# A change to a kernel

A Trainium2 kernel in Tile. Each change is traced through the code before it is run; then its result is given, and at the end why.

## The inputs

From the reference program:

~~~python
D_MODEL = 4096
BATCH = 1
SEQ = 256
DEPTH = 1
MIX_WIDTH = D_MODEL
CONV_WIDTH_CH = MIX_WIDTH // 2
ATTN_HEADS = 16
HEAD_DIM = 128
ATTN_WIDTH = ATTN_HEADS * HEAD_DIM
CONV_KERNEL = 31
DILATED_PATTERNS = ((128, 1), (512, 4), (2048, 16))
ATTN_BLOCK = 128
REL_BUCKETS = 32
REL_MAX_DISTANCE = 1024
NORM_EPS = 1e-6
LN_EPS = 1e-5
NEG_INF = -1e30
IN_SPLITS = (CONV_WIDTH_CH, CONV_WIDTH_CH, CONV_WIDTH_CH,
             ATTN_WIDTH, ATTN_WIDTH, ATTN_WIDTH, ATTN_WIDTH)
IN_WIDTH = sum(IN_SPLITS)
kernel_name = "hybrid_conformer_conv_dilated_window_attn_encoder"
_drawn_inputs = setup_inputs
def setup_inputs(seed: int = 0) -> dict:
    key = jax.random.key(seed)
    ks = jax.random.split(key, 12)
    f32 = jnp.float32
    x = jax.random.normal(ks[0], (BATCH, SEQ, D_MODEL), f32)
    norm_g = 1.0 + 0.02 * jax.random.normal(ks[1], (DEPTH, D_MODEL), f32)
    w_in = jax.random.normal(ks[2], (DEPTH, D_MODEL, IN_WIDTH), f32) * D_MODEL ** -0.5
    q_norm_g = 1.0 + 0.02 * jax.random.normal(ks[3], (DEPTH, HEAD_DIM), f32)
    k_norm_g = 1.0 + 0.02 * jax.random.normal(ks[4], (DEPTH, HEAD_DIM), f32)
    rel_bias = 0.5 * jax.random.normal(ks[5], (REL_BUCKETS, ATTN_HEADS), f32)
    conv_w = jax.random.normal(ks[6], (DEPTH, CONV_KERNEL, CONV_WIDTH_CH), f32) * CONV_KERNEL ** -0.5
    conv_b = 0.02 * jax.random.normal(ks[7], (DEPTH, CONV_WIDTH_CH), f32)
    conv_ln_g = 1.0 + 0.02 * jax.random.normal(ks[8], (DEPTH, CONV_WIDTH_CH), f32)
    conv_ln_b = 0.02 * jax.random.normal(ks[9], (DEPTH, CONV_WIDTH_CH), f32)
    w_out = jax.random.normal(ks[10], (DEPTH, MIX_WIDTH, D_MODEL), f32) * MIX_WIDTH ** -0.5
    return {"x": x, "norm_g": norm_g, "w_in": w_in, "q_norm_g": q_norm_g, "k_norm_g": k_norm_g,
            "rel_bias": rel_bias, "conv_w": conv_w, "conv_b": conv_b, "conv_ln_g": conv_ln_g,
            "conv_ln_b": conv_ln_b, "w_out": w_out}
def setup_inputs(seed=0):
    import zlib
    import numpy as np
    out = dict(_drawn_inputs(seed))
    spreads = {}
    factors = {'norm_g': 7.086,
     'q_norm_g': 8.0,
     'k_norm_g': 8.0,
     'conv_b': 5.978,
     'conv_ln_g': 8.0,
     'conv_ln_b': 8.0}
    for name, (base, spread) in spreads.items():
        noise = np.random.default_rng([zlib.crc32(name.encode()), seed]).standard_normal(out[name].shape)
        drawn = base * np.exp(spread * noise) if base else spread * noise
        out[name] = __import__('jax').numpy.asarray(drawn.astype(out[name].dtype))
    for name, factor in factors.items():
        out[name] = (out[name] * factor).astype(out[name].dtype)
    return out
~~~

## The kernel

This version passes the check below. Parts that the changes do not touch are left out, as marked.

~~~python
import math
from collections import deque
from contextlib import ExitStack
import numpy as np
import concourse.bass as bass
import concourse.tile as tile
from concourse import mybir
from concourse._compat import with_exitstack
F32 = mybir.dt.float32
F32R = mybir.dt.float32r
AF = mybir.ActivationFunctionType
ALU = mybir.AluOpType
AX = mybir.AxisListType
P = 128
S = 256
D = 4096
KT = D // P
NH = 16
DH = 128
CW = 2048
TAPS = 31
MID = TAPS // 2
NORM_EPS = 1e-6
LN_EPS = 1e-5
SCALE = DH ** -0.5
NEG = -1e30
RB = 32
NDEL = 2 * S
PRODUCT = 227
FILL, SAVED = ((0.97, 0.85), (1.0, 0.97)), (700, 1500)
RAW = 3
LANDING = 8500
# ... lines 33 to 35 left out
C4 = 16
# ... lines 37 to 60 left out
W_SLOTS, W_MORE = 4, 4
VECS = {"conv_b": 0, "ln_g": 16, "ln_b": 32, "q_g": 48, "k_g": 49}
def _relative():
    bucket, pattern = np.zeros(NDEL, np.int64), np.zeros(NDEL, np.float32)
    half, exact, dmax = RB // 2, RB // 4, 1024
    for m in range(NDEL):
        d = S - m
# ... lines 68 to 83 left out
class Lane:
    def __init__(self, width, engines=(0, 1)):
        self.gens = deque()
        self.width = width
        self.engines = engines
    def add(self, gen):
        self.gens.append(gen)
    def step(self, left, spend):
        spent = 0
        for gen in list(self.gens)[: self.width]:
            if any(left[i] <= 0 for i in self.engines):
                break
            try:
                cost = next(gen) or 0
            except StopIteration:
                self.gens.remove(gen)
                continue
            cost = cost if isinstance(cost, tuple) else (cost, 0)
            spend(*cost)
            spent += sum(cost)
        return spent
# ... lines 105 to 112 left out
    conv_w,
    bias_rows,
    y,
):
    nc = tc.nc
    xs = x[0].rearrange("(s p) d -> p s d", p=P)
    state = {"side": "side", "taps": True, "held": 0}
    const = ctx.enter_context(tc.tile_pool(name="const", bufs=1))
    sb = ctx.enter_context(tc.tile_pool(name="sb", bufs=1))
    ps = ctx.enter_context(tc.tile_pool(name="ps", bufs=1, space=bass.MemoryType.PSUM))
    def t4(name):
        return sb.tile([P, 4, 256], F32, tag="c4", bufs=C4, name=name)
    def t2(name):
        return sb.tile([P, 512], F32, tag="t2", bufs=5, name=name)
    def h2(name):
        return t2(name).rearrange("p (a b) -> p a b", a=2)
    def side(name):
        state["held"] += 1
        return ps.tile([P, 512], F32, tag=state["side"], bufs=4, name=name)
    ones = const.tile([P, P], F32, name="ones")
    nc.vector.memset(ones, 1.0 / CW)
    def rsqrt(src, shape, mul, eps, name, wait=True):
        n = int(np.prod(shape[1:]))
        tag, bufs = ("rs_small", 6) if n <= 32 else ("rs_big", 5)
        width = [P, S + 2] if tag == "rs_big" else shape
        v, r, t = (
            sb.tile(width, F32, tag=tag, bufs=bufs, name=name + i)[:, : shape[1]] for i in "vrt"
        )
        cost = 160 + n
        nc.vector.tensor_scalar(v, src, mul, eps, op0=ALU.mult, op1=ALU.add)
        yield cost
        if wait:
            yield from settled()
        nc.scalar.activation(r, v, AF.Sqrt)
        yield 0, 1400 + n
        if wait:
            yield from settled()
# ... lines 150 to 153 left out
        nc.vector.tensor_scalar(t, t, -0.5, 1.5, op0=ALU.mult, op1=ALU.add)
# ... lines 155 to 158 left out
    first_x = const.tile([P, KT + S], F32, name="first_x")
    g_cols = first_x[:, 0:KT]
    vec_cols = const.tile([P, 50], F32, name="vec_cols")
    def col(nm, i=0):
        return vec_cols[:, VECS[nm] + i : VECS[nm] + i + 1]
    n_pairs = KT // 2
    groups, n_in = GROUPS, N_IN
    NG = len(groups)
    left, now = [0, 0], [0]
    def spend(dve, act=0):
        left[0] -= dve
        left[1] -= act
    def landing(more=0):
        end = now[0] + LANDING + more
        while now[0] < end:
            yield
    def settled():
# ... lines 176 to 181 stand in the diff
        now[0] += ns
    raw_tiles = {}
    def load_pair(j, cuts=(0, 2048), between=None):
        g, jj = divmod(j, n_pairs)
        if g >= NG:
            return
        jj = ORDERS[g][jj]
        if groups[g][0] == "out":
            jj = (jj + n_pairs // 2) % n_pairs
        rt = sb.tile([P, 2048], F32, tag="raw", bufs=RAW, name=f"raw{j}")
# ... lines 192 to 197 left out
    def new_pair(j, nm):
        return [
            sb.tile([P, 2, S], F32R, tag=f"x{part}", bufs=n_pairs, name=f"{nm}{part}{j}")
# ... lines 201 to 204 left out
    def load_xT(k0, n, queue, tile_=None, at=0):
        t = t4(f"xT{k0}") if tile_ is None else tile_
        queue.dma_start(
            t[:, at : at + n, :].rearrange("p a b -> p (a b)"),
            x_cols[:, KT + S * k0 : KT + S * (k0 + n)],
# ... lines 210 to 214 left out
    def sum_squares():
        total = t4("squares")
        for i, k0 in enumerate(X_SQUARE.values()):
            t = t4(f"sq{k0}") if i else total
            if k0:
                nc.scalar.activation(t, x_tiles[k0], AF.Square)
            else:
                nc.scalar.activation(t[:, 0, :], xT[0], AF.Square)
                nc.scalar.activation(t[:, 1:, :], x_tiles[0][:, :3, :], AF.Square)
            spend(0, 1055)
            yield
            if i:
                nc.vector.tensor_add(total, total, t)
                spend(1225)
        total = flat(total)
        for n in (512, 256):
            nc.vector.tensor_add(total[:, :n], total[:, :n], total[:, n : 2 * n])
# ... lines 232 to 234 left out
        yield from finish_rstd(total[:, :S])
    def split_x(k):
# ... lines 237 to 241 left out
        nc.scalar.activation(h, src, AF.Copy, scale=g_cols[:, k : k + 1])
        nc.vector.scalar_tensor_tensor(
            l, src, g_cols[:, k : k + 1], h.bitcast(F32), op0=ALU.mult, op1=ALU.subtract
# ... lines 245 to 247 left out
    def split_xn(j):
        steps = 2 * j, 2 * j + 1
        for k in steps:
            nc.vector.scalar_tensor_tensor(
                xT[k], xT[k], g_cols[:, k : k + 1], state["rstd_row"], op0=ALU.mult, op1=ALU.mult
# ... lines 253 to 257 left out
        for i, k in enumerate(steps):
            nc.scalar.copy(h[:, i, :], xT[k])
# ... lines 260 to 277 left out
    def split_more(forced=False):
        for gen in list(split_gens)[: 2 if forced else N_SPLIT]:
            if left[0] <= 0 and not forced:
# ... lines 281 to 290 left out
    def block_sums(j, src_of, parts, out, name, small=False):
        a11, a21, a12, a22 = (by_block(src_of[2 * j + k])[:, s] for k in range(2) for s in range(2))
        t = t2(f"{name}_{j}")
# ... lines 294 to 302 left out
        if small:
            both = [sb.tile([P, 512], F32R, tag="toep", bufs=4, name=f"{name}p{j}{i}") for i in "hl"]
        else:
            both = sb.tile([P, 2, 512], F32R, tag="c4", bufs=C4, name=f"{name}p{j}")
            both = both[:, 0], both[:, 1]
        nc.scalar.copy(both[0], t)
# ... lines 309 to 316 left out
    def by_block(ap):
        if len(ap.shape) == 3:
            return ap.rearrange("p t (s a i) -> p (t s) a i", s=2, a=4)
        return ap.rearrange("p (s a i) -> p s a i", s=2, a=4) if len(ap.shape) == 2 else ap
    def finish_rstd(total):
        pm = side("rms")
        nc.tensor.matmul(pm[:, :S], ones, total, start=True, stop=True)
        for i in range(2):
            nc.tensor.matmul(
                pm[:, S + i : S + i + 1], total[:, P * i : P * i + P], ones[:, 0:1],
# ... lines 327 to 329 left out
        steps = rsqrt(pm[:, : S + 2], [P, S + 2], CW / D, NORM_EPS, "rx", wait=False)
        cost = next(steps)
        state["held"] -= 1
        yield cost
        r = yield from steps
        state["rstd_row"] = r[:, :S]
        state["rstd"] = [r[:, S + i : S + i + 1] for i in range(2)]
    gqk = const.tile([P, 1], F32, name="gqk")
    wT = const.tile([P, 16, TAPS], F32, name="wT")
    bias_dram = tc.dram_tile([NH, NDEL], F32, name="bias_dram")
    def setup_gen():
        for _ in range(8):
            yield
        nc.sync.dma_start(vec_cols, vecs)
# ... lines 344 to 350 stand in the diff
        for _ in range(4):
            yield
        nc.vector.tensor_add(tb[:, :NDEL], tb[:, :NDEL], tb[:, NDEL:])
        nc.sync.dma_start(bias_dram, tb[:, :NDEL])
        yield 600
    def woven(ap):
        return ap.rearrange("p (a b) -> p b a", a=2)
    def twice(ap):
        return bass.AP(tensor=ap.tensor, offset=ap.offset, ap=[ap.ap[0], [0, 2], *ap.ap[1:]])
    aT, cT, mixA = {}, {}, {}
# ... lines 361 to 367 left out
    def from_dram(ds, dsts, n):
        for d, dst in zip(ds, dsts):
            for b in range(4):
                nc.gpsimd.dma_start(
                    dst[32 * b : 32 * b + 32, :].rearrange("p (a n) -> p a n", a=4),
                    bass.AP(
                        tensor=d.tensor,
                        offset=d.offset + b * n,
                        ap=[[4 * n, 32], [P * n, 4], [1, n]],
                    ),
                )
    def through_dram(srcs, dsts, n, name, more=QUEUED):
        ds = to_dram(srcs, n, name)
        yield from landing(more - QUEUED)
        from_dram(ds, dsts, n)
        yield from landing(more)
    def flat(tile_):
        return tile_.rearrange("p a b -> p (a b)")
    def turn_blocks(tiles, name):
        out = []
        for i, tile_ in enumerate(tiles):
            tmp = flat(t4(f"{name}{i}"))
            view = tmp.rearrange("p (b t s i) -> p s t b i", b=4, t=4, s=2)
            for s in range(2):
                nc.vector.transpose(
                    view[:, s],
                    flat(tile_)[:, 512 * s : 512 * s + 512].rearrange(
                        "p (t b x) -> p t b x", t=4, b=4
                    ),
                )
                yield 700
            out.append(tmp)
        return out
    def turn_far(tiles, name):
# ... lines 402 to 408 stand in the diff
            AF.Copy, **scale,
        )
        return t
    def far_view(tile_):
        return flat(tile_).rearrange("p (a t s i) -> p (t s) a i", a=4, t=4, s=2)
    def turned(tile_):
        v = far_view(tile_)
        return [v[:, 2 * t : 2 * t + 2] for t in range(4)]
    a_dram = {}
    def glu_post(cb, a):
# ... lines 419 to 421 left out
        yield from landing()
        conv_ready[cb] = True
    def fetch_gen(cb):
        while cb not in conv_ready:
            yield
        far = t4(f"far_a{cb}")
        from_dram(a_dram[cb], [flat(far)], 256)
        yield from landing()
        aT[cb] = near(far, f"a{cb}")
        yield 0, 1150
    taps, made = deque(), deque()
    cps = deque((const.tile([P, 4, S], F32, name=f"cp{i}"), 0) for i in range(2))
    def conv_range(k):
        return k - MID, max(0, MID - k), min(S, S + MID - k)
    def conv_products(cb):
        while cb not in cT:
            yield
        a = aT[cb]
        while taps and taps[-1][0] == cb:
            if not cps or cps[0][1] > now[0]:
                yield
                continue
            _, k = taps.pop()
            cp, _ = cps.popleft()
            sh, lo, hi = conv_range(k)
            for t in range(4):
                nc.scalar.activation(
                    cp[:, t, lo:hi], a[:, t, lo + sh : hi + sh], AF.Copy,
                    scale=wT[:, 4 * cb + t, k : k + 1],
                )
                if t == 3:
                    made.append((k, cp, now[0] + SETTLED))
# ... lines 454 to 456 left out
    def add_by_transfer():
        if state["taps"] or not made or max(made[0][2], conv["until"]) > now[0]:
# ... lines 459 to 461 left out
        nc.gpsimd.dma_start(conv["sum"][:, :, lo:hi], cp[:, :, lo:hi], accum_op=ALU.add)
        conv["until"] = now[0] + LANDING + QUEUED
        cps.append((cp, conv["until"]))
        conv["n"] -= 1
    conv_first = {}
    def center_gen(cb):
        while cb not in aT:
            yield
        a = aT[cb]
        c = t4(f"cT{cb}")
        for t in range(4):
            ch = 4 * cb + t
            nc.scalar.activation(
                c[:, t, :], a[:, t, :], AF.Identity, bias=col("conv_b", ch),
                scale=wT[:, ch, MID : MID + 1],
            )
            if t % 2:
# ... lines 479 to 484 stand in the diff
        a = aT[cb]
        cT[cb] = c = conv["sum"] = conv_first[cb]
        order = sorted((k for k in range(TAPS) if k != MID), key=lambda k: abs(k - MID))
        taps.extend((cb, k) for k in order)
        conv["n"] = len(order)
        while conv["n"] or conv["until"] > now[0]:
            if left[0] <= 0 or conv["until"] > now[0]:
                yield
            elif state["taps"] and made and made[0][2] <= now[0]:
# ... lines 494 to 496 left out
                cps.append((cp, now[0] + SETTLED))
                conv["n"] -= 1
                yield 1225
            elif taps and left[0] > (0 if state["taps"] else 400):
# ... lines 501 to 503 left out
                for t in range(4):
                    nc.vector.scalar_tensor_tensor(
                        c[:, t, lo:hi], a[:, t, lo + sh : hi + sh],
                        wT[:, 4 * cb + t, k : k + 1], c[:, t, lo:hi],
                        op0=ALU.mult, op1=ALU.add,
                    )
                    yield 470
            else:
                yield
            if conv["n"] == 6 and cb < 3 and cb + 1 not in fetched:
# ... lines 514 to 519 stand in the diff
        return bass.AP(tensor=ap.tensor, offset=ap.offset, ap=[ap.ap[0], [0, 4], [1, S]])
    def channel_mean(srcs, name, tot=None):
        tot = t4(name + "tot") if tot is None else tot
        for i, src in enumerate(srcs[1:]):
            nc.vector.tensor_add(tot, srcs[0] if i == 0 else tot, src)
            yield 1220
        flat = tot.rearrange("p a b -> p (a b)")
        for n in (512, 256):
            nc.vector.tensor_add(flat[:, :n], flat[:, :n], flat[:, n : 2 * n])
            yield 160 + n
        tot = flat[:, :S]
        yield from settled()
        while not state["side"]:
# ... lines 533 to 539 stand in the diff
        while 3 not in conv_done:
            yield
        pm = yield from channel_mean([cT[cb] for cb in range(4)], "mu")
        mu = sb.tile([P, S + 2], F32, tag="rs_big", bufs=5, name="mu")[:, :S]
        nc.scalar.copy(mu, pm[:, :S])
        state["held"] -= 1
        yield 0, 400
        yield from settled()
        for cb in range(4):
# ... lines 549 to 567 stand in the diff
        yield from settled()
        for cb in range(4):
            for t in range(4):
                ch = 4 * cb + t
                while left[1] <= 0:
                    yield
                nc.scalar.activation(
                    cT[cb][:, t, :], cT[cb][:, t, :], AF.Silu,
                    bias=col("ln_b", ch), scale=col("ln_g", ch),
# ... lines 577 to 582 stand in the diff
        yield
# ... lines 584 to 601 stand in the diff
    def ag_post(hg, ag):
        yield
# ... lines 604 to 609 stand in the diff
        both = (qt[hg], kt[hg])
        for i, src in enumerate(both):
            v = src.rearrange("p a b -> p (a b)")
            for n in range(8):
                while left[1] <= 0:
                    yield
                junk = sb.tile([P, DH], F32, tag="junk", bufs=1, name=f"sq{hg}_{i}_{n}")
                nc.scalar.activation(
                    junk, v[:, DH * n : DH * n + DH], AF.Square,
                    accum_out=st[:, 8 * i + n : 8 * i + n + 1],
# ... lines 620 to 622 left out
        yield from settled()
        r = yield from rsqrt(st, [P, 16], 1.0 / DH, NORM_EPS, f"rqk{hg}")
        yield from settled()
        for i, src in enumerate(both):
            v = src.rearrange("p a b -> p (a b)")
            for n in range(8):
                while left[1] <= 0:
                    yield
                w_ = v[:, DH * n : DH * n + DH]
                nc.scalar.activation(
                    w_, w_, AF.Copy, scale=r[:, 8 * i + n : 8 * i + n + 1]
                )
                if n % 2:
# ... lines 636 to 644 stand in the diff
        while hg not in qk_ready:
            yield
        T = sb.tile([P, 512], F32, tag="toep", bufs=4, name=f"T{h}")
        nc.sync.dma_start(
            T[:, :384],
            bass.AP(
                tensor=bias_dram.tensor,
                offset=bias_dram.offset + h * NDEL + 1,
                ap=[[1, P], [1, 384]],
            ),
        )
# ... lines 656 to 696 stand in the diff
            pr.rearrange("p (c b x) -> p c b x", c=4, b=4),
# ... lines 698 to 716 stand in the diff
    progress = {"in": -1}
    mx = {}
    def mix_split_gen():
        waiting, later, done = list(ORDERS[N_IN]), [], 0
        while waiting or later:
            ready = [j for j in waiting if 2 * j in mix_ready and 2 * j + 1 in mix_ready]
            if not ready or progress["in"] < done + 3:
                if later:
                    j = later.pop(0)
# ... lines 726 to 728 left out
                continue
            j = ready[0]
            waiting.remove(j)
            done += 2
            h, l = new_pair(j, "m")
            nc.scalar.copy(by_block(h), mix_pairs[j])
            yield 0, 620
            nc.vector.tensor_sub(by_block(l), mix_pairs[j], by_block(h).bitcast(F32))
            for i in range(2):
                mh[2 * j + i], ml[2 * j + i] = h[:, i, :], l[:, i, :]
            yield 690
            if j in FUSED[N_IN]:
# ... lines 741 to 750 stand in the diff
        conv_lane.add(conv_gen(cb))
        center_lane.add(center_gen(cb))
        cp_lane.add(conv_products(cb))
    ln_lane.add(ln_gen())
# ... lines 755 to 761 stand in the diff
        credit(more)
        if left[0] > 0:
            split_more()
        for lane in lanes:
            lane.step(left, spend)
        add_by_transfer()
        for _ in range(0 if split_gens else 8):
            if not conv_lane.step(left, spend):
                break
        for _ in range(2):
            if left[1] > CP_MIN and state["taps"] and not split_gens:
                cp_lane.step(left, spend)
        for i in range(2):
            left[i] = min(left[i], SAVED[i])
    def more_rows():
        if split_gens:
            split_more(True)
        else:
            pump(PRODUCT)
    def busy():
        return head_lane.gens or gate_lane.gens
# ... lines 783 to 790 left out
    def half_tile(g, e):
        kind, idx = groups[g][:2]
        tile_ = t4(f"{kind}{idx}_{e}")
        flat = tile_.rearrange("p a b -> p (a b)")
        return tile_, flat.rearrange("p (s c) -> p s c", s=2)
    def evacuate(g, e, accs):
        rstd = state["rstd"]
        if e == 1:
            pair, tile_ = state["sig"]
        else:
            tile_, pair = half_tile(g, e)
            state["sig"] = pair, tile_
        for s in range(2):
            t = pair[:, s, :]
            if e == 0:
                nc.scalar.activation(t, accs[s], AF.Sigmoid, scale=rstd[s])
            else:
                nc.vector.scalar_tensor_tensor(t, accs[s], rstd[s], t, op0=ALU.mult, op1=ALU.mult)
# ... lines 809 to 833 left out
            post(g, e, tile_, pair)
    plain_tiles = {}
    def post(g, e, tile_, pair):
        kind, idx = groups[g][:2]
        if kind == "conv" and e == 1:
            post_lane.add(glu_post(idx, tile_))
        elif kind == "gate":
            post_lane.add(gate_post(2 * idx + e, tile_))
        elif kind == "agv" and e == 0:
# ... lines 843 to 848 stand in the diff
            kt[idx] = tile_
            post_lane.add(qk_norm(idx))
            for hh in range(4):
                head_lane.add(head_gen(idx, hh))
    more_tiles = {}
    accs = {}
    def products(n, e, part):
        g, k = divmod(n, KT)
        if k == 0 and part == 0:
            accs[(g, e)] = [
                ps.tile([P, 512], F32, tag="acc", bufs=4, name=f"acc{g}_{e}_{s}") for s in range(2)
# ... lines 860 to 862 left out
        wp = woven(stream.parts[key][part][:, 512 * e : 512 * e + 512])
        for s in range(2):
            a = accs[(g, e)][s]
            hs, ls = h[:, P * s : P * s + P], l[:, P * s : P * s + P]
            if part == 0:
                nc.tensor.matmul(a, hs, wp, start=k == 0, stop=False)
                nc.tensor.matmul(a, ls, wp, start=False, stop=False)
            else:
                nc.tensor.matmul(a, hs, wp, start=False, stop=k == KT - 1)
        credit(PRODUCT * (4 - 2 * part))
        if part == 1:
            if k == KT - 1:
                evacuate(g, e, accs.pop((g, e)))
# ... lines 876 to 878 left out
    class Stream:
        def __init__(self):
            self.held = {"ws": 0, "c4": 0}
# ... lines 882 to 885 left out
            for u in range(NG * n_pairs):
                g, slot = divmod(u, n_pairs)
                make = self.split_plain if g else self.split_one
                if ORDERS[g][slot] in FUSED[g]:
# ... lines 890 to 893 left out
        def room(self, n, more):
            held = self.held
            return held["ws"] + n <= W_SLOTS and held["c4"] + more <= self.more
        def tile(self, name, of, tag):
            self.held[tag] += 1
            self.tags.setdefault(of, []).append(tag)
            bufs, n = (W_SLOTS, 2048) if tag == "ws" else (C4, 1024)
            return sb.tile([P, n], F32R, tag=tag, bufs=bufs, name=name)
        def two(self, name, of):
            if self.room(0, 2):
                return [self.tile(f"{name}{i}", of, "c4") for i in range(2)]
            t = self.tile(name, of, "ws")
            return t[:, :1024], t[:, 1024:]
        def free(self, of):
            for tag in self.tags.pop(of):
                self.held[tag] -= 1
# ... lines 910 to 919 left out
        def split_one(self, u):
            def part(k):
                src = raw_tiles[u][:, k]
                h, l = self.two(f"wh{u}_{k}", (u, k))
                nc.scalar.copy(h, src)
# ... lines 925 to 927 left out
            def first():
# ... lines 929 to 933 left out
                nc.scalar.copy(h[:, b], src[:, b])
# ... lines 935 to 938 left out
        def split_plain(self, u):
# ... lines 940 to 942 left out
            def high(k):
                h = self.parts[(u, "h")][:, 1024 * k : 1024 * k + 1024]
                nc.scalar.copy(h, raw_tiles[u][:, k])
# ... lines 946 to 953 left out
        def split_fused(self, u):
            def blocks():
                return raw_tiles[u].rearrange("p k (e c) -> p (k e) c", e=2)
            def both(name, src, names):
                hl = self.two(f"{name}_{u}", (u, name))
                h, l = (t.rearrange("p (a c) -> p a c", a=2) for t in hl)
                nc.scalar.copy(h, src)
                nc.vector.tensor_sub(l, src, h.bitcast(F32))
                spend(1225, 1055)
                for i, nm in enumerate(names):
                    self.parts[(u, nm)] = (h[:, i, :], l[:, i, :])
# ... lines 965 to 969 left out
            def two():
                r = blocks()
                t = self.tile(f"b22_{u}", (u, "b22"), "c4" if self.room(0, 1) else "ws")
                h, l = t[:, 0:512], t[:, 512:1024]
                nc.scalar.copy(h, r[:, 2, :])
                for _ in range(2):
                    left[1] = max(left[1], 1)
                    cp_lane.step(left, spend)
# ... lines 978 to 984 left out
            def four():
                both("t42", blocks()[:, 1:3, :], ("t4", "t2"))
            return [(TWO, one), (((0, 1), (1, 0)), two), (TWO, three), (TWO, four)]
        def bank(self, g, name, tag):
            return ps.tile([P, 512], F32, tag=tag, bufs=4, name=f"{name}_{g}")
        def triple(self, acc, a, b, start, stop):
            h, l = (woven(part) for part in b)
# ... lines 992 to 994 left out
            credit(3 * PRODUCT)
        def add(self):
            return next(self.adding, None)
        def before(self):
            while self.step():
                pass
        def group(self, g):
            last_group, into = g == NG - 1, groups[g][0] == "out"
            tags = ("side", "acc") if g % 2 else ("acc", "side")
# ... lines 1004 to 1010 stand in the diff
            firsts = [s for s, j in enumerate(ORDERS[g]) if j in FUSED[g]]
            window = range(1, (firsts + [n_pairs - 3])[0])
            for slot, j in enumerate(ORDERS[g]):
                u = g * n_pairs + slot
                state["side"] = tags[1] if slot in window and len(window) > 4 else None
                state["taps"] = not firsts
                if g == n_in - 1:
                    progress["in"] = 2 * slot
                self.more = W_MORE if firsts and slot + 2 >= firsts[0] else 0
                if slot == 7 and into:
                    for e in range(2):
                        c = groups[g][2 + e]
                        t = t4(f"xr{g}_{e}").rearrange("p a b -> p (a b)")
                        t = t.rearrange("p (s c) -> p s c", s=2)
                        nc.sync.dma_start(t, xs[:, :, c : c + 512])
                        xr_tiles[(g, e)] = t
                if slot == 14 and not into and groups[g][0] in EVAC_TABLE:
                    nc.scalar.activation(warm, ones[:, 0:1], EVAC_TABLE[groups[g][0]])
                if j in FUSED[g]:
# ... lines 1030 to 1041 stand in the diff
                        self.adding = self.add_more(g, more)
# ... lines 1043 to 1049 stand in the diff
                while self.add():
                    pass
                for e in range(2):
                    for s in range(2):
                        self.before()
                        self.plain_last(u, j, rows, s, e, one)
                        acc = one[f"c{s + 1}{e + 1}"]
                        if into:
                            end = last_group and (s, e) == (1, 1)
                            add_out(g, e, s, acc, (nc.scalar, nc.sync) if end else (nc.sync,))
                        else:
                            evacuate_sum(g, e, s, acc)
                    if not into:
                        pump()
# ... lines 1064 to 1066 left out
        def fused(self, u, a, one, more, first, last):
# ... lines 1068 to 1070 left out
            ):
                self.before()
                own = acc is more["m1"]
                self.triple(acc, a[an], self.parts.pop((u, bn)), own and first, own and last)
                if freed:
                    self.free((u, freed))
            sums = (
                (more["m5"], "s1", "t1"), (more["m7"], "s3", "t3"),
                (more["m6"], "s2", "t2"), (one["c21"], "a22", "t4"),
            )
            for part in range(2):
                for acc, an, bn in sums:
                    self.before()
                    own = acc is not one["c21"]
                    (ah, al), b = a[an], woven(self.parts[(u, bn)][part])
# ... lines 1086 to 1089 left out
                    credit((2 - part) * PRODUCT)
# ... lines 1091 to 1095 left out
        def blocks_of(self, u, j, rows, part):
            w = self.parts[(u, part)]
            for k in range(2):
                a = [rows[i][2 * j + k] for i in range(2)]
                yield (
                    [[t[:, P * s : P * s + P] for t in a] for s in range(2)],
                    [
                        woven(w[:, 1024 * k + 512 * e : 1024 * k + 512 * e + 512])
# ... lines 1104 to 1106 left out
        def plain(self, u, j, rows, one, first):
            for part in "hl":
                for e in range(2):
# ... lines 1110 to 1117 left out
                    credit((8 if part == "h" else 4) * PRODUCT)
                    self.add()
                    if part == "h":
                        pump()
                del self.parts[(u, part)]
                self.free((u, part))
            pump()
        def plain_last(self, u, j, rows, s, e, one):
# ... lines 1126 to 1132 left out
            credit(6 * PRODUCT)
        def add_more(self, g, more):
            u = t2(f"us{g}")
            into = groups[g][0] == "out"
            if into:
                r = [[xr_tiles[(g, e)][:, s, :] for e in range(2)] for s in range(2)]
                m1, v = t2(f"m1s{g}"), t2(f"vs{g}")
# ... lines 1140 to 1144 left out
            nc.scalar.copy(m1, more["m1"])
# ... lines 1146 to 1170 left out
    nc.scalar.dma_start(first_x, x_cols[:, 0 : KT + S])
    xT[0] = first_x[:, KT:]
    x_tiles[0] = t4("xT1")
# ... lines 1174 to 1179 left out
    nc.scalar.copy(warm, ones[:, 0:1])
    spin = side("spin")
    for _ in range(11):
        nc.tensor.matmul(spin[:, :P], ones, ones, start=True, stop=True)
    state["held"] = 0
# ... lines 1185 to 1188 left out
    for g in range(n_in):
        if g > 0:
# ... lines 1191 to 1195 left out
            continue
        for k in range(KT):
# ... lines 1198 to 1226 left out
            if "rstd_row" in state:
                split_gens.extend(split_xn(j) for j in range(n_xn, (n - 1) // 2))
                n_xn = max(n_xn, (n - 1) // 2)
            pump()
    progress["in"] = KT + 2
    mix_lane.engines = ()
    for g in range(n_in, NG):
        stream.group(g)
def _layout(i):
    def cols(a):
        return a.reshape(-1, P).T
# ... lines 1238 to 1251 left out
    x_cols = i["x"][0].T.reshape(KT, P, S).transpose(1, 0, 2).reshape(P, KT * S)
    vecs = [i[n][0] for n in ("conv_b", "conv_ln_g", "conv_ln_b", "q_norm_g", "k_norm_g")]
    return {
        "x": i["x"],
        "x_cols": np.concatenate([cols(i["norm_g"][0]), x_cols], axis=1),
        "w": w.reshape(len(GROUPS), n_pairs, P, 2048),
        "vecs": np.concatenate([cols(v) for v in vecs], axis=1),
        "conv_w": i["conv_w"][0].T.reshape(16, P, TAPS).transpose(1, 0, 2).reshape(P, -1),
        "bias_rows": np.concatenate(
            [i["rel_bias"].T[:, bucket], np.tile(pattern, (NH, 1))], axis=1
        ),
    }
_OUT = ((1, S, D), "float32")
def kernel(**inputs):
# ... lines 1266 to 1270 left out
    for name, a in feed.items():
        a = np.ascontiguousarray(a)
        arrays[f"in_{name}_dram"] = a
        args.append(
            nc.dram_tensor(
                f"in_{name}_dram", a.shape, mybir.dt.from_np(a.dtype), kind="ExternalInput"
            ).ap()
        )
    args.append(
        nc.dram_tensor(
            "out_dram", _OUT[0], mybir.dt.from_np(np.dtype(_OUT[1])), kind="ExternalOutput"
# ... lines 1282 to 1287 left out
~~~

## The check

Each version is built for the chip and then run in the instruction-level simulator with its race detector on. The run must end, and the outputs must be finite and agree with the reference within bounds. A version can fail by a data race, a semaphore race, a deadlock, NaN or inf, wrong values, a read of memory that it has not written, or a refusal by the build. The simulator fills memory that was never written with NaN and refuses most reads of bytes that still belong to an earlier tile. Tile gives a tile its slot at its first write; tiles of one tag take their slots in the order in which the code first writes them, while other ready work may be reordered; a deadlock over slots is found when the kernel is built.

## Change 1, to the kernel above

~~~diff
--- before.py
+++ after.py
@@ -176,6 +176,9 @@
         end = now[0] + SETTLED
         while now[0] < end:
             yield
+    def engine(i):
+        while left[i] <= 0:
+            yield
     def credit(ns):
         for i in range(2):
             left[i] += FILL[state["taps"]][i] * ns
@@ -344,7 +347,9 @@
         nc.sync.dma_start(wT.rearrange("p a b -> p (a b)"), conv_w)
         for _ in range(4):
             yield
-        nc.vector.tensor_mul(gqk, col("q_g"), col("k_g"))
+        nc.vector.scalar_tensor_tensor(
+            gqk, col("q_g"), SCALE, col("k_g"), op0=ALU.mult, op1=ALU.mult
+        )
         yield
         tb = t4("tb").rearrange("p a b -> p (a b)")[0:NH, :]
         nc.sync.dma_start(tb, bias_rows)
@@ -402,7 +407,7 @@
         tmps = yield from turn_blocks(tiles, name)
         yield from through_dram(tmps, [flat(t) for t in tiles], 256, name)
     def near(far, name, **scale):
-        t = t4(name)
+        t = sb.tile([P, 4, 256], scale.pop("dtype", F32), tag="c4", bufs=C4, name=name)
         nc.scalar.activation(
             t.rearrange("p t (s a i) -> p (t s) a i", s=2, a=4),
             flat(far).rearrange("p (a t s i) -> p (t s) a i", a=4, t=4, s=2),
@@ -479,6 +484,7 @@
                 yield 0, 1020
         yield from settled()
         conv_first[cb] = c
+        __import__("sys").stderr.write(f"EV {now[0]/1000*216/PRODUCT:.1f} conv_first {cb}\n")
     def conv_gen(cb):
         while cb not in conv_first:
             yield
@@ -514,6 +520,7 @@
                 fetched.add(cb + 1)
                 fetch_lane.add(fetch_gen(cb + 1))
         conv_done[cb] = True
+        __import__("sys").stderr.write(f"EV {now[0]/1000*216/PRODUCT:.1f} conv_done {cb}\n")
     fetched = set()
     conv_done = {}
     def bcast4(ap):
@@ -533,7 +540,7 @@
             yield
         pm = side(name + "pm")
         nc.tensor.matmul(pm[:, :S], ones, tot, start=True, stop=True)
-        yield
+        yield from settled()
         return pm
     ln_done = {}
     def ln_gen():
@@ -549,19 +556,26 @@
             nc.vector.tensor_sub(cT[cb], cT[cb], bcast4(mu))
             yield 1220
         yield from settled()
-        sq = [t4(f"sq{cb}") for cb in range(4)]
+        total = None
         for cb in range(4):
             while left[1] <= 0:
                 yield
-            nc.scalar.activation(sq[cb], cT[cb], AF.Square)
+            sq = t4(f"sq{cb}")
+            nc.scalar.activation(sq, cT[cb], AF.Square)
             yield 0, 1050
-        yield from settled()
-        pv = yield from channel_mean(sq, "va", sq[0])
+            if not total:
+                total = sq
+                continue
+            yield from settled()
+            nc.vector.tensor_add(total, total, sq)
+            yield 1225
+        pv = yield from channel_mean([total], "va", total)
         steps = rsqrt(pv[:, :S], [P, S], 1.0, LN_EPS, "rc")
         cost = next(steps)
         state["held"] -= 1
         yield cost
         r = yield from steps
+        state["far_g"] = True
         for cb in range(4):
             nc.vector.tensor_mul(cT[cb], cT[cb], bcast4(r))
             yield 1220
@@ -577,6 +591,7 @@
                 )
                 yield 0, 600
             ln_done[cb] = True
+            __import__("sys").stderr.write(f"EV {now[0]/1000*216/PRODUCT:.1f} ln_done {cb}\n")
     mix_ready, mix_pairs = {}, {}
     g_dram = {}
     def gate_post(cb, g):
@@ -584,18 +599,28 @@
         tmps = yield from turn_blocks([g], f"turn_g{cb}")
         g_dram[cb] = to_dram(tmps, 256, f"turn_g{cb}")
     def gated_gen():
-        while 3 not in conv_done:
-            yield
+        while "far_g" not in state:
+            yield
+        far = {}
+        def fetch(cb):
+            if cb < 4:
+                far[cb] = t4(f"far_g{cb}"), now[0] + LANDING
+                from_dram(g_dram[cb], [flat(far[cb][0])], 256)
+        fetch(0)
+        yield
+        fetch(1)
         for cb in range(4):
-            g = t4(f"far_g{cb}")
-            from_dram(g_dram[cb], [flat(g)], 256)
-            yield from landing()
+            g, landed = far.pop(cb)
+            while now[0] < landed:
+                yield
             while cb not in ln_done:
                 yield
             c = by_block(cT[cb])
             nc.vector.tensor_mul(c, c, far_view(g))
+            fetch(cb + 2)
             for t in range(4):
                 mix_ready[NH + 4 * cb + t] = c[:, 2 * t : 2 * t + 2]
+            t or __import__("sys").stderr.write(f"EV {now[0]/1000*216/PRODUCT:.1f} gated {cb}\n")
             for j in range(2):
                 mix_pairs[NH // 2 + 2 * cb + j] = c[:, 4 * j : 4 * j + 4]
             yield 1225
@@ -604,6 +629,7 @@
         yield from turn_far([ag], f"turn_ag{hg}")
         mixA[hg] = ag
     vt, qt, kt = {}, {}, {}
+    qh, ql, kh, kl, vh, vl = {}, {}, {}, {}, {}, {}
     qk_ready = {}
     def qk_norm(hg):
         st = sb.tile([P, 16], F32, tag="rs_small", bufs=6, name=f"ssqk{hg}")
@@ -636,9 +662,31 @@
                     yield 0, 800
         yield from settled()
         yield from turn_far([qt[hg], kt[hg]], f"turn_qk{hg}")
-        qt[hg] = near(qt[hg], f"near_q{hg}", scale=gqk)
-        yield 0, 1150
+        kh[hg] = near(kt[hg], f"kh{hg}", dtype=F32R)
+        nc.vector.tensor_scalar(flat(qt[hg]), flat(qt[hg]), gqk, None, op0=ALU.mult)
+        yield 690, 1150
+        yield from settled()
+        qh[hg] = near(qt[hg], f"qh{hg}", dtype=F32R)
+        kl[hg] = sb.tile([P, 4, 256], F32R, tag="c4", bufs=C4, name=f"kl{hg}")
+        nc.vector.tensor_sub(by_block(kl[hg]), far_view(kt[hg]), by_block(kh[hg]).bitcast(F32))
+        yield 1225, 1150
+        yield from settled()
+        ql[hg] = sb.tile([P, 4, 256], F32R, tag="c4", bufs=C4, name=f"ql{hg}")
+        nc.vector.tensor_sub(by_block(ql[hg]), far_view(qt[hg]), by_block(qh[hg]).bitcast(F32))
+        yield 1225
         qk_ready[hg] = True
+        __import__("sys").stderr.write(f"EV {now[0]/1000*216/PRODUCT:.1f} qk_ready {hg}\n")
+    def split_v(hg):
+        yield
+        h = sb.tile([P, 2, 512], F32R, tag="c4", bufs=C4, name=f"vh{hg}")
+        nc.scalar.copy(h, vt[hg])
+        yield 0, 1055
+        yield from settled()
+        yield from engine(0)
+        l = sb.tile([P, 2, 512], F32R, tag="c4", bufs=C4, name=f"vl{hg}")
+        nc.vector.tensor_sub(l, vt.pop(hg), h.bitcast(F32))
+        vh[hg], vl[hg] = h, l
+        yield 1225
     def head_gen(hg, hh):
         h = 4 * hg + hh
         hs = slice(DH * hh, DH * hh + DH)
@@ -656,41 +704,53 @@
         yield from landing()
         while not state["side"]:
             yield
+        __import__("sys").stderr.write(f"EV {now[0]/1000*216/PRODUCT:.1f} psc {h}\n")
         psc = side(f"psc{h}").rearrange("p (i j) -> p i j", i=2)
         for it in range(2):
-            nc.tensor.matmul(
-                psc[:, it, :], qt[hg][:, hh, P * it : P * it + P], turned(kt[hg])[hh],
-                start=True, stop=True,
-            )
+            a = [q[hg][:, hh, P * it : P * it + P] for q in (qh, ql)]
+            b = [woven(k[hg][:, hh, :]) for k in (kh, kl)]
+            nc.tensor.matmul(psc[:, it, :], a[0], b[0], start=True, stop=False)
+            nc.tensor.matmul(psc[:, it, :], a[1], b[0], start=False, stop=False)
+            nc.tensor.matmul(psc[:, it, :], a[0], b[1], start=False, stop=True)
         yield
+        yield from engine(0)
         pr = t2(f"pr{h}")
         pi = pr.rearrange("p (i j) -> p i j", i=2)
-        window = bass.AP(
-            tensor=T.tensor, offset=T.offset + S - 1, ap=[T.ap[0], [P, 2], [-1, 256]]
-        )
-        nc.vector.scalar_tensor_tensor(pi, psc, SCALE, window, op0=ALU.mult, op1=ALU.add)
-        state["held"] -= 1
         nm = sb.tile([P, 2], F32, tag="st", bufs=8, name=f"nm{h}")
         z = sb.tile([P, 2], F32, tag="st", bufs=8, name=f"z{h}")
-        nc.vector.reduce_max(nm, pi, axis=AX.X, negate=True)
-        yield 1370
-        yield from settled()
+        for it in range(2):
+            nc.vector.tensor_tensor_reduce(
+                pi[:, it, :].rearrange("p (s t) -> p t s", s=2),
+                psc[:, it, :].rearrange("p (t s) -> p t s", s=2),
+                bass.AP(
+                    tensor=T.tensor, offset=T.offset + S - 1 + P * it,
+                    ap=[T.ap[0], [-1, P], [-P, 2]],
+                ),
+                -1.0, 3e38, ALU.add, ALU.min, nm[:, it : it + 1],
+            )
+        state["held"] -= 1
+        yield 960
+        yield from settled()
+        yield from engine(1)
         for it in range(2):
             nc.scalar.activation(
                 pi[:, it, :], pi[:, it, :], AF.Exp,
-                bias=nm[:, it : it + 1], accum_out=z[:, it : it + 1],
+                bias=nm[:, it : it + 1], scale=-1.0, accum_out=z[:, it : it + 1],
             )
         yield 0, 1380
         yield from settled()
+        yield from engine(0)
         nc.vector.reciprocal(z, z)
         yield 160
         yield from settled()
+        yield from engine(1)
         for it in range(2):
             nc.scalar.activation(
                 pi[:, it, :], pi[:, it, :], AF.Copy, scale=z[:, it : it + 1]
             )
         yield 0, 1000
         yield from settled()
+        yield from engine(0)
         tmp = T
         nc.vector.transpose(
             tmp.rearrange("p (b c i) -> p c b i", b=4, c=4),
@@ -698,19 +758,31 @@
         )
         yield 700
         yield from through_dram([tmp], [pr], 128, f"turn_p{h}", 3 * QUEUED)
-        pT = pr.rearrange("p (a i j x) -> p j i a x", a=4, i=2, j=2)
-        while hg not in mixA or not state["side"]:
+        yield from engine(1)
+        ph = sb.tile([P, 512], F32R, tag="toep", bufs=4, name=f"ph{h}")
+        nc.scalar.copy(ph, pr)
+        yield 0, 620
+        yield from settled()
+        yield from engine(0)
+        pl = sb.tile([P, 512], F32R, tag="t2", bufs=5, name=f"pl{h}")
+        nc.vector.tensor_sub(pl, pr, ph.bitcast(F32))
+        yield 690
+        while hg not in mixA or hg not in vh or not state["side"]:
             yield
         po = side(f"po{h}")
         for jt in range(2):
-            nc.tensor.matmul(
-                po[:, :S], vt[hg][:, jt, hs], pT[:, jt], start=jt == 0, stop=jt == 1
-            )
+            a = [v[hg][:, jt, hs] for v in (vh, vl)]
+            b = [p.rearrange("p (a i j x) -> p j a x i", a=4, i=2, j=2)[:, jt] for p in (ph, pl)]
+            nc.tensor.matmul(po[:, :S], a[0], b[0], start=jt == 0, stop=False)
+            nc.tensor.matmul(po[:, :S], a[1], b[0], start=False, stop=False)
+            nc.tensor.matmul(po[:, :S], a[0], b[1], start=False, stop=jt == 1)
         yield
+        yield from engine(0)
         m = turned(mixA[hg])[hh]
-        nc.vector.tensor_mul(m, m, by_block(po[:, :S]))
+        nc.vector.tensor_mul(m, m, po[:, :S].rearrange("p (a x i) -> p i a x", a=4, i=2))
         state["held"] -= 1
         mix_ready[h] = m
+        __import__("sys").stderr.write(f"EV {now[0]/1000*216/PRODUCT:.1f} head_done {h}\n")
         mix_pairs[h // 2] = far_view(mixA[hg])[:, hh // 2 * 4 : hh // 2 * 4 + 4]
         yield 415
     mh, ml = {}, {}
@@ -741,10 +813,10 @@
                 yield from block_sums(j, src_of=mix_ready, parts=(mh, ml), out=mx, name="ms")
             elif j in FUSED[-1]:
                 later.append(j)
-    post_lane, head_lane, gate_lane, mix_lane = Lane(2, (0,)), Lane(4), Lane(1, ()), Lane(1)
+    post_lane, head_lane, gate_lane, mix_lane = Lane(2, (0,)), Lane(4, ()), Lane(1, ()), Lane(1)
     fetch_lane, ag_lane = Lane(1, (1,)), Lane(1, ())
     conv_lane, ln_lane, cp_lane = Lane(1, ()), Lane(1, (0,)), Lane(1, (1,))
-    center_lane = Lane(1, (1,))
+    center_lane, v_lane = Lane(1, (1,)), Lane(1, ())
     post_lane.add(setup_gen())
     fetch_lane.add(fetch_gen(0))
     for cb in range(4):
@@ -755,7 +827,7 @@
     gate_lane.add(gated_gen())
     mix_lane.add(mix_split_gen())
     lanes = (
-        gate_lane, fetch_lane, center_lane, ag_lane, post_lane, head_lane, ln_lane, ln_lane, post_lane,
+        gate_lane, fetch_lane, center_lane, ag_lane, v_lane, post_lane, head_lane, *4 * (ln_lane,), post_lane,
         mix_lane, mix_lane,
     )
     def pump(more=0):
@@ -843,6 +915,7 @@
             ag_lane.add(ag_post(idx, tile_))
         elif kind == "agv":
             vt[idx] = pair
+            v_lane.add(split_v(idx))
         elif kind == "qk" and e == 0:
             qt[idx] = tile_
         elif kind == "qk":
@@ -1004,7 +1077,8 @@
             rows, sums = ((mh, ml), mx) if into else ((xnh, xnl), xsum)
             while state["held"]:
                 state["side"] = None
-                pump(PRODUCT)
+                __import__("sys").stderr.write(f"EV {now[0]/1000*216/PRODUCT:.1f} STALLpump1 g{g}\n"); pump(PRODUCT)
+            __import__("sys").stderr.write(f"EV {now[0]/1000*216/PRODUCT:.1f} GROUP {g}\n")
             one = {n: self.bank(g, n, tags[0]) for n in ("c11", "c21", "c12", "c22")}
             more = None
             fused_left = n_fused = len(FUSED[g])
@@ -1030,12 +1104,12 @@
                     if more is None:
                         while into and (j not in mx or busy()):
                             state["side"] = tags[1]
-                            pump(PRODUCT)
+                            __import__("sys").stderr.write(f"EV {now[0]/1000*216/PRODUCT:.1f} STALLpump2 g{g}\n"); pump(PRODUCT)
                         state["side"] = None
                         more = {n: self.bank(g, n, tags[1]) for n in ("m1", "m5", "m6", "m7")}
                     first, last = fused_left == n_fused, fused_left == 1
                     while j not in sums:
-                        more_rows()
+                        __import__("sys").stderr.write(f"EV {now[0]/1000*216/PRODUCT:.1f} STALLrow g{g} s{slot}\n"); more_rows()
                     self.fused(u, sums[j], one, more, first, last)
                     fused_left -= 1
                     if last:
@@ -1043,7 +1117,7 @@
                     continue
                 for k in (2 * j, 2 * j + 1):
                     while k not in rows[0]:
-                        more_rows()
+                        __import__("sys").stderr.write(f"EV {now[0]/1000*216/PRODUCT:.1f} STALLrow g{g} s{slot}\n"); more_rows()
                 if slot < n_pairs - 1:
                     self.plain(u, j, rows, one, slot == 0)
                     continue
~~~

### Trace

1. The diff, hunk by hunk.
 - `engine(i)`: a new generator, no memory.
 - `gqk`: one `scalar_tensor_tensor`, now q_g·SCALE·k_g, shape [128,1].
 - `near`: the dtype becomes selectable; tag c4.
 - EV prints: build-time text only.
 - `channel_mean`: waits `settled()` after the matmul, so one "side" bank is held longer.
 - `ln_gen`: four `sq` tiles become a running `total`; `state["far_g"]` is set.
 - `gated_gen`: two prefetched c4 tiles.
 - `qk_norm`: qh, kh, ql, kl, F32R, tag c4.
 - `split_v`: vh, vl, tag c4, in a new lane.
 - `head_gen`: three F32R products for the scores, `tensor_tensor_reduce`, ph in toep, pl in t2, six products for po.
 - Lanes: `head_lane` has no engine gate, `v_lane` is added and `ln_lane` is stepped four times.

2. `gqk`. `vec_cols` is loaded in the same generator before this read. Scores used to be scaled by `SCALE` at the bias add. That scale is gone there and sits in `gqk`, which multiplies q once in `nc.vector.tensor_scalar(flat(qt[hg]), flat(qt[hg]), gqk, None, op0=ALU.mult)`. The old `scale=gqk` on `near` is gone too, so the factor is applied exactly once.

3. q/k layouts. After `turn_far`, qt and kt hold the far layout "(a t s i)". `near` writes "p t (s a i)". For kl, `by_block(kl[hg])` views a 3-D tile as [P,8,4,32], and `far_view(kt[hg])` is also [P,8,4,32]. `by_block(kh[hg]).bitcast(F32)` matches. The scaling of qt is in place and precedes both reads of qt. Is anything read under an old name? `turned(kt[hg])` and `qt[hg][:, hh...]` are gone from the heads; the heads wait on `qk_ready`, set after ql is emitted.

4. Scores. Moving operand `woven(k[hg][:, hh, :])` is "(a b) -> b a" with a=2, so output column n=2b+a holds j=128a+b. The reduce reads `psc[:, it, :]` as "(t s) -> t s", s=2: element (t,s) is column 2t+s, thus j=128s+t. It writes `pi[:, it]` viewed "(s t) -> t s", address 128s+t. The window address is 255+128·it−t−128s, which equals 255+128·it−j, the old window. Trips: it=0, t=127, s=1 gives 0; it=1, t=s=0 gives 383. T is loaded over 0..383, so no unwritten byte is read.

5. PSUM groups. psc is 512 fp32, one bank. For it=0 the flags are start, none, stop on columns 0..255; then it=1 starts on 256..511. The Trainium skill (PSUM) says a `first_mm` clears the bits of the whole bank × quadrant but not its data. Group 0 is finished by then, since matmuls complete in program order, so its sum stands. For po: start at jt=0 only, five accumulations after, stop at jt=1. All six write columns 0..255. This closes.

6. Softmax sign. `tensor_tensor_reduce(out, psc, window, -1.0, 3e38, add, min, nm)`: read as (psc+bias)·(−1), min from 3e38, nm = −max. Then Exp with `scale=-1.0` and bias nm gives exp(x−max). Masked entries are +1e30 in pi, below 3e38, and go to exp(−1e30)=0. One input is PSUM and one SBUF; the Trainium skill (PSUM) allows at most one PSUM tensor input on VectorE. The argument order is not printed anywhere else; the values chosen fit only that reading.

7. P·V. pr is "(a i j x)". The new view is "p j a x i", so column (a,x,i) of po. The final multiply reads po as "(a x i) -> i a x", shape [P,2,4,32], matching m from `turned`, also [P,2,4,32]. Rows j are the partitions in both versions. Stationary `v[hg][:, jt, hs]` slices [P,2,512], as vt did.

8. toep, 4 slots. A head holds T until its transfer to DRAM (`tmp = T`, then `through_dram`), and only then ph. At width 4 the heads hold at most one each: T0..T3, then ph0 after T0's last read, and so on. T4 is created only after head 0 finishes. Any `small` block sums add to this, but their callers are left out.

9. t2, 5 slots. pr lives until `tensor_sub(pl, pr, ...)`. With four heads: pr0..pr3, then pl0 as the fifth; that subtraction ends pr0, so pl1 takes its slot. Peak 5. Is another t2 live then? `block_sums` takes one, and `add_more` takes `us{g}`. Then pl0 waits for that sixth tile. Its release comes from DVE and ACT work, which may be issued ahead of pl0, so it frees. It closes into a cycle only if that work first needs another t2 tile written after pl0. The `add_more` lines deciding this are left out. In an output group all heads end first: `while into and (j not in mx or busy())`. So the exposure is limited to the input groups.

10. c4, 16 slots. Per head group: before, q, k, v, ag = 4; now qh, ql, kh, kl, vh, vl, ag = 7. cT adds 4, one or two aT, and Stream up to `W_MORE` = 4 when a fused slot is near: 7+4+1+4 = 16, plus transients. That is tight. Against it, `sq` falls from four tiles to a total and one passing tile, and far_g is delayed until `far_g`, after the variance. qt, kt and vt end at their split. An over-count need not deadlock, since heads release theirs using toep, t2 and PSUM tiles only. The group order is left out, so the peak cannot be formed.

11. LN. `total = sq` at cb=0; cb=1..3 add in. `channel_mean([total], "va", total)` skips the loop, folds 1024→512→256 and multiplies by ones, as before. A tile object is truthy in `if not total` barring an unusual override.

12. `gated_gen`. `fetch(0)` and `fetch(1)` read `g_dram`, set in `gate_post`; the new start is later than `3 in conv_done`, so key 0 is no less available. After cb, `fetch(cb+2)`; cb=2 asks for 4 and returns. `t or ...` uses the loop's last t=3 and merely skips the print.

13. Loops that wait. `engine(i)` inside `head_lane` yields, and every stall loop calls `pump(PRODUCT)`, which credits `left`, or `more_rows`, which does so once `split_gens` is empty. `busy()` does not count `v_lane`, but heads wait on `hg not in vh`, so v is done first. st tag: nm and z for four heads = 8 of 8, as before. A held po is freed in the same generator, so `while state["held"]` ends.

14. Ordering. All new accesses are on Tile tiles or DRAM tiles with traced accessors, so no hand-made semaphore arises. F32R tiles feeding matmuls are each written as F32R by copy, `near` or `tensor_sub`. The missing l·l term is the same scheme as the kernel's `triple`-style split products.

15. Weighing. Layouts, signs, flags and lifetimes close. The riskiest new access is the score reduce through the woven view, closed by `ap=[T.ap[0], [-1, P], [-P, 2]]` matching column 2t+s. What remains is a possible slot cycle in c4 or t2, not shown by the printed lines. The forecast is that it passes, with deadlock as the chief alternative.

Verdict before the run: it passes the check (chance of passing: 66 in 100).

### Result

The version deadlocked.

~~~text
DeadlockException: Deadlock detected!
Tile pl12_9893 (needed by I-9894, InstTensorTensor from kernel.py::768) is waiting for a slot of tag 't2' of pool 'sb' (bufs=5); all of that tag's slots are held by ms_3_9882, pr12_9366, pr13_9382, pr14_9387, pr15_9414.
Tile raw231_9922 (needed by I-9923, InstDMACopy from kernel.py::197) is waiting for a slot of tag 'raw' of pool 'sb' (bufs=3); all of that tag's slots are held by raw228_9770, raw229_9818, raw230_9867.
If the tiles on a line above must be live at the same time, raise bufs= for their tag or give some of them another tag.
  line 1358, in kernel: with tile.TileContext(nc) as tc, tc.manual_schedule():
~~~

## Trying a fix

Step 9 names this fault: `pr12` to `pr15` plus `ms_3` fill the five `t2` slots, and `pl12` is the sixth. Here `ms_3` has later uses that cannot pass the waiting subtraction. `pl` must therefore be created only outside `block_sums`, and likewise outside `add_more`'s `us` tile.

~~~diff
--- before.py
+++ after.py
@@ -117,5 +117,5 @@
     nc = tc.nc
     xs = x[0].rearrange("(s p) d -> p s d", p=P)
-    state = {"side": "side", "taps": True, "held": 0}
+    state = {"side": "side", "taps": True, "held": 0, "sums": 0, "adding": False}
     const = ctx.enter_context(tc.tile_pool(name="const", bufs=1))
     sb = ctx.enter_context(tc.tile_pool(name="sb", bufs=1))
@@ -292,5 +292,9 @@
             j, src_of=xT, parts=(xnh, xnl), out=xsum, name="xs", small=j in SUMS[5:]
         )
-    def block_sums(j, src_of, parts, out, name, small=False):
+    def block_sums(*args, **kwargs):
+        state["sums"] += 1
+        yield from block_steps(*args, **kwargs)
+        state["sums"] -= 1
+    def block_steps(j, src_of, parts, out, name, small=False):
         a11, a21, a12, a22 = (by_block(src_of[2 * j + k])[:, s] for k in range(2) for s in range(2))
         t = t2(f"{name}_{j}")
@@ -765,4 +769,6 @@
         yield from settled()
         yield from engine(0)
+        while state["sums"] or state["adding"]:
+            yield
         pl = sb.tile([P, 512], F32R, tag="t2", bufs=5, name=f"pl{h}")
         nc.vector.tensor_sub(pl, pr, ph.bitcast(F32))
@@ -1115,4 +1121,5 @@
                     if last:
                         self.adding = self.add_more(g, more)
+                        state["adding"] = True
                     continue
                 for k in (2 * j, 2 * j + 1):
@@ -1124,4 +1131,5 @@
                 while self.add():
                     pass
+                state["adding"] = False
                 for e in range(2):
                     for s in range(2):
~~~

At each `pl` the other `t2` tiles are now ended in code order, so four `pr` or `pl` tiles plus the new one make five, with no added memory. Sums that start afterwards meet four head tiles, as before the change. The wait ends because neither sums nor adding needs a head. Later heads may keep `c4` or `toep` tiles longer, and left-out lines may overlap `us` with `ms`; those are the main risks. Chance of passing: 66 in 100.

The patched version passed the check.

The pass confirms that the deadlock goes once each `pl` waits for `state["sums"]` and `state["adding"]`; the patched version was not run on a chip. It cures the fault with more order than needed: the wait holds even with `t2` slots free, giving up that overlap. That `ms_3` has later uses behind the subtraction is a guess at left-out lines, as is the end of `us`. The `adding` part is not proven alone.

## Why change 1 failed

The deciding rule, from the message and the check's description, is that a tile needs a free slot at its first write. Here the waiting instruction itself reads a holder, `nc.vector.tensor_sub(pl, pr, ph.bitcast(F32))`, so that `pr12` cannot free its slot first. `pr13` to `pr15` end only at the subtractions into their own, later `pl` tiles. Before the change the product read `pr` directly, so a head held one `t2` tile, and 4 + 1 = 5 fitted beside one `block_sums`.

On a chip. The build stops while the instructions are being ordered, so no program exists and nothing reaches a chip.

The trace in hindsight. Step 9 went wrong. It counted "Peak 5" for the heads, named `block_sums` as a further user, then closed with "which may be issued ahead of pl0, so it frees". That was assumed: no printed line puts the remaining reads of `t` ahead of `pl`. The sum was available from the printed code.

It also held the exposure to the input groups, citing `while into and (j not in mx or busy())`. That guard stands before the banks of `more`, so it covers `add_more` in an output group, not `block_sums`. Its body calls `pump(PRODUCT)`, which steps `head_lane` and `mix_lane` together, so heads and `ms` tiles can overlap there. The further test, whether the `t2` holder needs another `t2` tile, was too narrow: under `tc.manual_schedule()`, a holder whose later reads merely stand behind the waiting write on its engine suffices.

Step 15 then ranked this below a pass. Step 10's c4 worry did not appear in the message, and the patched version passes with `C4` unchanged. Its reason was still false: heads do not release their tiles "using toep, t2 and PSUM tiles only", since they wait for `hg not in vh`, and `split_v` needs two c4 tiles to end that wait.

To carry over. When a change adds a tile to a shared tag, sum the holders of every generator that can run in the same pump, and compare with `bufs`. Where the sum is larger, do not count on a holder's remaining reads being issued before the waiting write unless the code shows it, least of all where the waiting instruction itself reads a holder.
